# A change to a kernel

A Trainium2 kernel in raw Bass. Each change is traced through the code before it is run; then its result is given, and at the end why.

## The inputs

From the reference program:

~~~python
D_MODEL = 1024
BATCH = 1
SEQ = 1024
DEPTH = 2
GRID_W = 64
CTX_LEN = 256
N_MOD = 6
EPS = 1e-6
ROPE_BASE = 10000.0
QBLK = 128
NEG_INF = -1e30
A_HEADS = 12
A_NOPE = 64
A_ROPE = 32
A_QK = A_NOPE + A_ROPE
A_V = 64
A_Q_LORA = 256
A_KV_LORA = 128
A_IN = A_Q_LORA + A_KV_LORA + A_ROPE
B_GROUPS = 4
B_GDIM = 64
B_WIDTH = B_GROUPS * B_GDIM
EVEN_IN = A_IN + B_WIDTH
EVEN_MIX = A_HEADS * A_V + B_WIDTH
C_HEADS = 12
C_KV_HEADS = 4
C_GROUP = C_HEADS // C_KV_HEADS
C_HDIM = 64
C_WINDOW = 128
C_QW = C_HEADS * C_HDIM
C_KW = C_KV_HEADS * C_HDIM
D_GROUPS = 4
D_GDIM = 64
D_WIDTH = D_GROUPS * D_GDIM
D_WINDOWS = (2, 4, 8, 16)
ODD_IN = C_QW + 2 * C_KW + D_WIDTH
ODD_MIX = C_QW + D_WIDTH
D_FF = 2816
CONV_W = 3
N_EVEN = (DEPTH + 1) // 2
N_ODD = DEPTH // 2
kernel_name = 'hybrid_mla_fnet_swa_pool_dit'
_drawn_inputs = setup_inputs
def setup_inputs(seed: int = 0) -> dict:
    key = jax.random.key(seed)
    ks = iter(jax.random.split(key, 32))
    D = D_MODEL
    def nrm(shape, scale):
        return jax.random.normal(next(ks), shape, jnp.float32) * scale
    def gain(shape):
        return 1.0 + nrm(shape, 0.02)
    return {
        'x': nrm((BATCH, SEQ, D), 1.0),
        'c': nrm((BATCH, D), 1.0),
        'ctx': nrm((BATCH, CTX_LEN, D), 1.0),
        'c_ctx': nrm((D,), 1.0),
        'mod_w': nrm((DEPTH, D, N_MOD * D), 0.5 * D ** -0.5),
        'mod_b': nrm((DEPTH, N_MOD * D), 0.01),
        'norm1_g': gain((DEPTH, D)),
        'norm2_g': gain((DEPTH, D)),
        'mla_w_in': nrm((N_EVEN, D, EVEN_IN), D ** -0.5),
        'mla_cq_g': gain((N_EVEN, A_Q_LORA)),
        'mla_ckv_g': gain((N_EVEN, A_KV_LORA)),
        'mla_w_uq': nrm((N_EVEN, A_Q_LORA, A_HEADS * A_QK), A_Q_LORA ** -0.5),
        'mla_w_ukv': nrm((N_EVEN, A_KV_LORA, A_HEADS * (A_NOPE + A_V)), A_KV_LORA ** -0.5),
        'mla_q_g': gain((N_EVEN, A_QK)),
        'mla_k_g': gain((N_EVEN, A_QK)),
        'fnet_w': nrm((N_EVEN, B_GROUPS, B_GDIM, B_GDIM), B_GDIM ** -0.5),
        'even_w_out': nrm((N_EVEN, EVEN_MIX, D), EVEN_MIX ** -0.5),
        'win_w_in': nrm((N_ODD, D, ODD_IN), D ** -0.5),
        'win_q_g': gain((N_ODD, C_HDIM)),
        'win_k_g': gain((N_ODD, C_HDIM)),
        'win_sink': nrm((N_ODD, C_KV_HEADS, C_GROUP), 0.5),
        'pool_w': nrm((N_ODD, D_GROUPS, D_GDIM, D_GDIM), D_GDIM ** -0.5),
        'pool_scale': 0.5 + nrm((N_ODD, D_WIDTH), 0.1),
        'odd_w_out': nrm((N_ODD, ODD_MIX, D), ODD_MIX ** -0.5),
        'ffn_up': nrm((DEPTH, D, 2 * D_FF), D ** -0.5),
        'ffn_conv_w': nrm((DEPTH, CONV_W, 2 * D_FF), CONV_W ** -0.5),
        'ffn_conv_b': nrm((DEPTH, 2 * D_FF), 0.01),
        'ffn_down': nrm((DEPTH, D_FF, D), D_FF ** -0.5),
    }
def setup_inputs(seed=0):
    import zlib
    import numpy as np
    out = dict(_drawn_inputs(seed))
    spreads = {}
    factors = {'ctx': 3.727,
     'mod_b': 4.363,
     'norm1_g': 8.0,
     'norm2_g': 6.51,
     'mla_cq_g': 8.0,
     'mla_ckv_g': 8.0,
     'mla_q_g': 8.0,
     'mla_k_g': 8.0,
     'win_q_g': 8.0,
     'win_k_g': 8.0,
     'win_sink': 8.0,
     'pool_scale': 4.642,
     'ffn_conv_b': 8.0}
    for name, (base, spread) in spreads.items():
        noise = np.random.default_rng([zlib.crc32(name.encode()), seed]).standard_normal(out[name].shape)
        drawn = base * np.exp(spread * noise) if base else spread * noise
        out[name] = __import__('jax').numpy.asarray(drawn.astype(out[name].dtype))
    for name, factor in factors.items():
        out[name] = (out[name] * factor).astype(out[name].dtype)
    return out
~~~

## The kernel

This version passes the check below. Parts that the changes do not touch are left out, as marked.

~~~python
from contextlib import ExitStack, contextmanager
from itertools import count
import numpy as np
import concourse.bass as bass
from concourse import mybir
F32 = mybir.dt.float32
BF16 = mybir.dt.bfloat16
F32R = mybir.dt.float32r
ALU = mybir.AluOpType
ACT = mybir.ActivationFunctionType
AX_X = mybir.AxisListType.X
ds = bass.ds
P = 128
D = 1024
KT = D // P
SEQ, CTX = 1024, 256
T = SEQ + CTX
GRID_W = 64
# ... lines 19 to 27 left out
C_HEADS, C_KV, C_HD = 12, 4, 64
C_GROUP = C_HEADS // C_KV
# ... lines 30 to 38 left out
def constants():
# ... lines 40 to 61 left out
    def rope(dim):
        n = dim // 4
        inv = np.float32(10000.0) ** (-np.arange(n, dtype=np.float32) / np.float32(n))
        row, col = (t // GRID_W).astype(np.float32), (t % GRID_W).astype(np.float32)
# ... lines 66 to 90 left out
def program(nc, a, out):
    ctx = ExitStack()
    with ctx:
# ... lines 94 to 133 left out
        def input_and_mods(norm, rhs, take):
# ... lines 135 to 149 left out
            row = [big(at + 34 * KT, BANK), big(O_H + 4 * T, BANK)]
# ... lines 151 to 156 left out
            def steps(m, k):
                if m == 0:
                    return range(2 * k, 2 * k + 2)
                first = 2 * KT + (KT - 1) * (m - 1) + k - (k >= m)
                return range(first, min(first + (k != m - 1), LATER))
            with ExitStack() as c2:
# ... lines 163 to 199 left out
                def _(pool):
                    pool.memset(sil, 0.0).then_inc(s["zero"], 1)
                @block.scalar
                def _(act):
# ... lines 204 to 208 left out
                    def rows(g):
# ... lines 210 to 212 left out
                        act.activation(row[g % 2], ps(MB[g], BANK), ACT.Copy).then_inc(s["rowc"], 1)
                    act.wait_ge(s["in"], 16)
                    act.wait_ge(s["zero"], 1)
# ... lines 216 to 230 left out
                def _(pe):
# ... lines 232 to 236 left out
                    def turn(g):
# ... lines 238 to 240 left out
                        for q in range(4):
                            mm = pe.matmul(ps(CB, 32)[:, 8 * q:8 * q + 8], row[g % 2][:, q * P:(q + 1) * P],
# ... lines 243 to 252 left out
                    for m in range(TILES):
# ... lines 254 to 259 left out
                        for k in range(KT):
# ... lines 261 to 270 left out
                            for i in steps(m, k):
# ... lines 272 to 325 left out
        def split_norm(tag, layer, which, n, uh, ul, lnb, tt1, end=ARENA):
            chunks = [c for c in CH if c[0] < n]
            streams = [x for x in STREAMS if x[0] < n]
            s = {n_: nc.alloc_semaphore(tag + n_) for n_ in ("sq", "sum", "acc", "ln", "rinv", "t", "uh", "ul")}
            acc = big(end - T, T)
            sq = [big(end - (4 - b) * T, T) for b in range(2)]
            tt = [acc, tt1]
            class parts:
                sems = s
                halves = uh, ul
                def square(act, k):
# ... lines 337 to 340 left out
                    act.activation((acc if k == 0 else sq[k % 2])[:, :n], X[:, k, 0:n], ACT.Square)\
                        .then_inc(s["sq"], 1)
# ... lines 343 to 360 left out
                def add(dve, k):
                    dve.wait_ge(s["sq"], k + 1)
                    if k >= 2:
                        dve.wait_ge(s["sum"], k - 1)
                    dve.tensor_tensor(acc[:, :n], acc[:, :n], sq[k % 2][:, :n], ALU.add).then_inc(s["sum"], 1)
# ... lines 366 to 386 left out
        class Chunked:
            def __init__(self, tag, layer, which, n, seq, u, sq, acc, tt, banks):
                self.s = {n_: nc.alloc_semaphore(tag + n_) for n_ in ("sq", "sum", "acc", "ln", "rinv", "t", "uh", "ul")}
# ... lines 390 to 394 left out
                self.sq = [big(off, T) for off in sq]
# ... lines 396 to 401 left out
            def square(self, act, i):
# ... lines 403 to 407 left out
                act.activation((self.sq[i % 2] if m else self.acc)[:, lo:hi], X[:, m, lo:hi], ACT.Square)\
                    .then_inc(self.s["sq"], 1)
            def add(self, dve, i):
# ... lines 411 to 413 left out
                dve.wait_ge(self.s["sq"], i + 1)
                if self.adds(i) > 1:
                    dve.wait_ge(self.s["sum"], self.adds(i) - 1)
                dve.tensor_tensor(self.acc[:, lo:hi], self.acc[:, lo:hi], self.sq[i % 2][:, lo:hi], ALU.add)\
# ... lines 418 to 740 left out
            names = {n_: [nc.alloc_semaphore(tag + n_)] * 2 for n_ in ("hi", "lo")}
# ... lines 742 to 746 left out
        def ffn(layer, n, norm, ahead, after=None, nxt=None, stored=None):
# ... lines 748 to 753 left out
            with ExitStack() as c2:
# ... lines 755 to 779 left out
                EARLY = 5
# ... lines 781 to 801 left out
                def _(sp):
# ... lines 803 to 808 left out
                    def group(g, before, after):
                        for place in (1, 2, 3, 4):
# ... lines 811 to 814 left out
                            if (place < 4 or after) and (before or place >= TILES):
# ... lines 816 to 833 left out
                def _(pool):
                    for m in range(1, KT if after else 0):
                        after.add(pool, m)
                @block.tensor
                def _(pe):
                    def three(targets, wh, wl, first, final):
                        for p_, w_ in enumerate((wh, wh, wl)):
                            for bank, xh, xl in targets:
                                x_ = xl if p_ == 1 else xh
                                mm = pe.matmul(ps(bank, x_.shape[-1]), w_, x_, start=first and p_ == 0, stop=final and p_ == 2)
# ... lines 844 to 858 left out
                    def first():
                        def one(c, place, k):
                            norm.ready(pe, c, k)
                            mm = three(u(k, [(c, UPB[place] + c)]), Wh[place][:, k, :], Wl[place][:, k, :],
                                       k == 0, k == KT - 1)
                            if (c, k) == (NC - 1, KT - 1):
                                mm.then_inc(s["up"], 1)
                        def totals():
                            for later in range(1, NC):
                                norm.total(pe, later)
                        if TILES == 2:
                            for place in range(2):
                                split(0, place)
                            for k in range(KT):
                                for place in range(2):
                                    one(0, place, k)
                                if k == 3:
                                    totals()
                        for c in range(TILES - 1, NC):
                            for place in range(2):
                                if c == 0:
                                    split(0, place)
                                for k in range(KT):
                                    one(c, place, k)
                                    if (c, place, k) == (0, 0, 3):
                                        totals()
                        split(0, 2)
                        for c, bank in THIRD:
                            if c == 2:
                                pe.wait_ge(s["conv"], 1)
                            for k in range(KT):
                                mm = three(u(k, [(c, bank)]), Wh[0][:, k, :], Wl[0][:, k, :], k == 0, k == KT - 1)
                        mm.then_inc(s["up"], 1)
# ... lines 892 to 905 left out
                    def tail():
# ... lines 907 to 912 left out
                        for r, (m, c) in enumerate(by_chunk[:EARLY]):
                            part(TB[r], m, c, 0, True, False)
                        for r, (m, c) in enumerate(by_chunk):
# ... lines 916 to 918 left out
                            if r == EARLY:
# ... lines 920 to 922 left out
                            if r >= EARLY:
                                part(TB[r % len(TB)], m, c, 0, True, False)
                            part(TB[r % len(TB)], m, c, 1, False, True).then_inc(s["y"], 1)
                            if after and (m, c) == (1, 1):
                                after.total(pe, 0)
                    def group(g, before, after):
# ... lines 929 to 933 left out
                        else:
                            first()
# ... lines 936 to 938 left out
                def _(act):
# ... lines 940 to 967 left out
                    def tail():
# ... lines 969 to 978 left out
                        if after:
                            for m in range(KT):
                                act.wait_ge(s["acc"], NO * LAST + m + 1)
                                after.square(act, m)
                                if m in (3, 6):
                                    nxt.high(act, m // 6)
                            after.inverse(act, 0)
                            after.high(act, 0, 0, 4)
                    def group(g, before, after):
# ... lines 988 to 1004 left out
                        if after:
# ... lines 1006 to 1023 left out
                def _(dve):
# ... lines 1025 to 1070 left out
                    def tail():
# ... lines 1072 to 1096 left out
                        if not after:
# ... lines 1098 to 1106 left out
                        after.apply(dve, 0, lambda k: nth(KT + 2 + k), 0, 4)
                        for r in range(KT + 6, NO):
                            nth(r)
                    def group(g, before, after):
# ... lines 1111 to 1126 left out
                        if after:
# ... lines 1128 to 1142 left out
        O_H = O_MIX + KT * T
# ... lines 1144 to 1156 left out
        def latents_and_fourier():
# ... lines 1158 to 1164 left out
            sq = take(2, T)
# ... lines 1166 to 1180 left out
            with ExitStack() as c2:
                s = {n: sem("lf_" + n) for n in
                     ("w", "df", "dc", "sq", "acc", "ln", "rinv", "u", "v", "vc", "zero", "eo", "fw", "fwc",
# ... lines 1184 to 1192 left out
                def _(pool):
                    pool.memset(O[:, :, 0:1], 0.0).then_inc(s["zero"], 1)
                @block.scalar
                def _(act):
                    act.preload_act_table_set("natural_log_exp_and_others")
                    n = 0
                    for i, (tiles, width, _) in enumerate(parts):
                        for t_ in tiles:
                            if n >= 2:
                                act.wait_ge(s["acc"], n - 1)
                            act.activation(sq[:, n % 2, :], H[:, t_, :], ACT.Square).then_inc(s["sq"], 1)
# ... lines 1204 to 1222 left out
                def _(pe):
# ... lines 1224 to 1229 left out
                    for i, (tiles, _, _) in enumerate(parts):
                        for t_ in tiles:
                            pe.wait_ge(s["sq"], n + 1)
                            for c, (lo, hi) in enumerate(CH):
                                mm = pe.matmul(ps(3 * i + c, hi - lo), ones, sq[:, n % 2, lo:hi],
# ... lines 1235 to 1239 left out
                    pe.wait_ge(s["zero"], 1)
# ... lines 1241 to 1332 left out
        def heads0():
# ... lines 1334 to 1343 left out
            qh, ql, kh, kl = [halves(kind) for kind in ("qh", "ql", "kh", "kl")]
# ... lines 1345 to 1352 left out
            raw, sq = [[Xf[:, rest + (2 * x + n) * BANK:rest + (2 * x + n + 1) * BANK] for n in range(2)] for x in range(2)]
# ... lines 1354 to 1361 left out
            qb = Uf[:, 7800:7800 + T // 2].bitcast(BF16)
            kb = Uf[:, 7800 + T // 2:7800 + T].bitcast(BF16)
# ... lines 1364 to 1373 left out
            with ExitStack() as c2:
                s = {n: sem("h0_" + n) for n in
                     ("tab", "w0", "w1", "one", "zero", "pad", "kr", "krc", "krt", "krm", "krp", "krs", "S", "P", "PV", "raw", "rawc",
                      "sq", "nt", "rt", "ln", "rinv", "t1", "ts", "ta", "out", "hi", "lo", "cast", "vs", "mx", "mc", "mn", "mrow",
# ... lines 1378 to 1382 left out
                def steps_at(v):
# ... lines 1384 to 1387 left out
                    return {17: [("max", 8)], 18: [("row", 0)]}.get(v, [])
# ... lines 1389 to 1405 left out
                def _(pool):
                    pool.memset(sk[0:64, :], 0.0).then_inc(s["zero"], 1)
                    pool.wait_ge(s["zero"], 1)
                    for n, x in enumerate((*kh, *kl, *qh, *ql)):
                        pool.memset(x[96:P, :].bitcast(F32), 0.0).then_inc(s["pad"], 1)
                        pool.wait_ge(s["pad"], n + 1)
                    for b in range(2):
                        pool.memset(kh[b][96:97, :].bitcast(F32), 1.0).then_inc(s["one"], 1)
                    pool.wait_ge(s["one"], 2)
# ... lines 1415 to 1417 left out
                    def cast(p, w):
                        lo, hi = CH[w % 3]
                        src, dst = (kh[p % 2], kb) if w < 3 else (qh[p % 2], qb)
                        if w == 0:
                            at_least(pool, "mx", NM * p)
                        pool.wait_ge(s["hi"], 6 * p + w + 1)
                        pool.tensor_copy(dst[0:A_QK, lo:hi], src[0:A_QK, lo:hi].bitcast(F32)).then_inc(s["cast"], 1)
                    def add(h, u):
# ... lines 1426 to 1430 left out
                        elif u < 10:
# ... lines 1432 to 1437 left out
                    for w in range(6):
                        cast(0, w)
                    for h in range(A_HEADS):
                        for u in range(1, NU):
                            if h < LAST and u == 2:
                                values(h + 1)
                            if h < LAST:
                                for w in {3: (0,), 4: (1, 2), 5: (3, 4), 6: (5,)}.get(u, ()):
                                    cast(h + 1, w)
                            add(h, u)
                @block.tensor
                def _(pe):
                    def three(out, b, keys, lo, hi):
                        pe.matmul(out, kh[b][:, keys], qh[b][:, lo:hi], start=True, stop=False)
                        pe.matmul(out, kh[b][:, keys], ql[b][:, lo:hi], start=False, stop=False)
                        return pe.matmul(out, kl[b][:, keys], qh[b][:, lo:hi], start=False, stop=True)
                    def qk(h, b, u):
                        for n in range(2):
                            i = 2 * u + n
                            if u < 10:
                                at_least(pe, "P", NS * h + i - 2)
                                if u == 0 and isinstance(h, int) and h == 0:
                                    pe.wait_ge(s["one"], 2)
# ... lines 1461 to 1500 left out
                    def project(p, b, use, w):
                        lo, hi = CH[w % 3]
                        if w == 0:
                            pe.wait_ge(s[f"w{b}"], 16 * use + 16)
                            at_least(pe, "sq", 6 * p)
                        elif w == 1:
                            at_least(pe, "fin", p - 1)
                        elif w == 5:
                            pe.wait_ge(s["sq"], 6 * p + 5)
                            pe.wait_ge(s["t1"], 2 * p + 2)
                        else:
                            pe.wait_ge(s["sq"], 6 * p + (w - 1 if w < 5 else w))
# ... lines 1513 to 1520 left out
                    def squares(p, w):
                        lo, hi = CH[w % 3]
                        pe.wait_ge(s["sq"], 6 * p + w + 1)
# ... lines 1524 to 1526 left out
                        src = sk[0:A_QK, lo:hi] if w < 3 else sq[w % 2][0:A_QK, :hi - lo]
                        pe.matmul(ps(NB[w % 2], hi - lo, slice(0, A_QK)), ones[0:A_QK, 0:A_QK], src,
                                  start=True, stop=True).then_inc(s["nt"], 1)
# ... lines 1530 to 1534 left out
                    def step(kind, n, p, b, use):
# ... lines 1536 to 1540 left out
                        if kind == "max" and n < 8:
                            if n == 0:
                                pe.wait_ge(s["cast"], 6 * p + 4)
                            if n == 4:
                                pe.wait_ge(s["cast"], 6 * p + 5)
                            for c, (lo, hi) in enumerate(CH):
                                if (n, c) == (0, 1):
                                    pe.wait_ge(s["out"], 6 * p + 5)
                                if (n, c) == (0, 2):
                                    continue
                                if (n, c) == (1, 0):
                                    pe.wait_ge(s["lo"], 6 * p + 5)
                                    pe.matmul(ps(MB[2], T - CH[2][0]), qb[0:A_QK, 0:P], kb[0:A_QK, CH[2][0]:T],
                                              start=True, stop=True).then_inc(s["mx"], 1)
                                at_least(pe, "mc", NM * p + max(3 * n + c - 2, 0))
                                pe.matmul(ps(MB[c], hi - lo), qb[0:A_QK, n * P:(n + 1) * P],
                                          kb[0:A_QK, lo:hi], start=True, stop=True).then_inc(s["mx"], 1)
                        if kind == "max" and n == 8:
                            pe.wait_ge(s["cast"], 6 * p + 6)
                            for c in range(2):
                                pe.wait_ge(s["mc"], NM * p + 3 * n + c - 2)
                                pe.matmul(ps(MB[c], CTX), qb[0:A_QK, SEQ + c * P:SEQ + (c + 1) * P],
                                          kb[0:A_QK, SEQ:T], start=True, stop=True).then_inc(s["mx"], 1)
                        if kind == "row":
                            pe.wait_ge(s["mn"], p + 1)
# ... lines 1566 to 1569 left out
                    def head(h, b, use, prep, before):
                        for u in range(NU):
                            if u + 1 < NU:
                                qk(h, b, u + 1)
                            elif prep:
# ... lines 1575 to 1577 left out
                            for v in (2 * u, 2 * u + 1):
                                if v % 2:
                                    pv(h, b, u)
                                for one in steps_at(v) if prep else []:
                                    step(*one, h + 1, 1 - b, use)
                    pe.wait_ge(s["tab"], 16)
                    for c, (lo, hi) in enumerate(CH):
                        pe.wait_ge(s["kr"], 1)
                        pe.wait_ge(s["zero"], 1)
# ... lines 1587 to 1591 left out
                    for u in range(NU):
                        for one in steps_of(u):
                            step(*one, 0, 0, 0)
# ... lines 1595 to 1603 left out
                def _(act):
                    def project(p, w):
# ... lines 1606 to 1608 left out
                        if w < 3:
# ... lines 1610 to 1612 left out
                            act.activation(sk[0:64, lo:hi], ps(PB[w], n, slice(0, 64)), ACT.Square).then_inc(s["sq"], 1)
                        else:
                            at_least(act, "nt", 6 * p + w - 1)
# ... lines 1616 to 1619 left out
                            act.activation(sq[w % 2][0:96, :n], ps(PB[w], n, slice(0, 96)), ACT.Square)\
                                .then_inc(s["sq"], 1)
                    def inverse(p, w):
                        lo, hi = CH[w % 3]
                        n = hi - lo
                        act.wait_ge(s["nt"], 6 * p + w + 1)
# ... lines 1626 to 1631 left out
                    def high(p, b, w):
                        lo, hi = CH[w % 3]
                        act.wait_ge(s["out"], 6 * p + w + 1)
                        if isinstance(p, int) and p < 2 and w == 0:
                            act.wait_ge(s["pad"], 8)
                        act.activation((kh if w < 3 else qh)[b][0:96, lo:hi], ps(NB[w % 2], hi - lo, slice(0, 96)), ACT.Copy)\
                            .then_inc(s["hi"], 1)
                    def step(kind, n, p, b):
# ... lines 1640 to 1646 left out
                        if kind == "row":
# ... lines 1648 to 1666 left out
                    def head(h, b, prep, before):
                        for u in range(NU):
                            if u + 1 < NU:
                                exps(h, b, u + 1)
                            elif prep:
# ... lines 1672 to 1674 left out
                            if prep:
                                for one in steps_of(u):
                                    step(*one, h + 1, 1 - b)
# ... lines 1678 to 1681 left out
                    act.wait_ge(s["zero"], 1)
# ... lines 1683 to 1687 left out
                    for u in range(NU):
                        for one in steps_of(u):
                            step(*one, 0, 0)
# ... lines 1691 to 1698 left out
                def _(dve):
# ... lines 1700 to 1734 left out
                    def turn(p, w):
                        lo, hi = CH[w % 3]
                        n = hi - lo
                        dve.wait_ge(s["sq"], 6 * p + w + 1)
# ... lines 1739 to 1742 left out
                    def low(p, b, w):
                        lo, hi = CH[w % 3]
                        h_, l_ = (kh, kl) if w < 3 else (qh, ql)
# ... lines 1746 to 1748 left out
                    def step(kind, n, p, b):
# ... lines 1750 to 1755 left out
                        if kind == "max":
                            for c, (lo, hi) in enumerate(CH if n < 8 else CH[2:] * 2):
                                r = 3 * n + c
                                dve.wait_ge(s["mx"], NM * p + r + 1)
                                if r == 0:
                                    at_least(dve, "mn", p)
                                dve.reduce_max(mc[:, r:r + 1], ps(MB[c], hi - lo), AX_X).then_inc(s["mc"], 1)
                        if kind == "row":
# ... lines 1764 to 1767 left out
                            dve.tensor_scalar(mcb[:, 8:10], mc[:, 24:26], -1.0, None, ALU.mult).then_inc(s["mn"], 1)
# ... lines 1769 to 1779 left out
                    def steps(p, b):
                        for u in range(NU):
                            for one in steps_of(u):
                                step(*one, p, b)
                    steps(0, 0)
                    steps(1, 1)
                    with dve.Fori(0, 5) as i:
                        finish(2 * i, i, 0)
                        steps(2 * i + 2, 0)
                        finish(2 * i + 1, i, 1)
                        steps(2 * i + 3, 1)
# ... lines 1791 to 1813 left out
        ffn(0, T, norm0, ahead0, after=norm10, nxt=ahead1)
# ... lines 1815 to 1891 left out
        def heads1():
# ... lines 1893 to 1902 left out
            QS = 4
            qh, ql = halves("qh", QS, SEQ), halves("ql", QS, SEQ)
# ... lines 1905 to 1907 left out
            ks, kh = halves("ks", 2, T), halves("kh", 2, T)
            acc = [plain(SEQ) for _ in range(2)]
            qb = [plain(SEQ // 2).bitcast(BF16) for _ in range(C_GROUP)]
            kb = [plain(T // 2).bitcast(BF16) for _ in range(2)]
            mc = plain(C_GROUP * 8)
            mcb = plain(C_GROUP * 4).bitcast(BF16)
            s8 = plain(C_HEADS)
            sq = [QK1[:, 1:4:2, SEQ:T], acc[1][:, 0:BANK].rearrange("p (a b) -> p a b", b=CTX)]
            early_b = [acc[0][:, 256 * n:256 * n + 256].bitcast(BF16) for n in range(3)]
            stages = [(place("h1_stage_h", take(2, CTX), 2, CTX),
                       place("h1_stage_l", O_QK1, KT, T)[:, 5:8:2, SEQ:T])]
            for b in range(3):
                stages.append([place(f"h1_stage_{kind}{b}", at_pr[b] + n * BANK, 2, CTX) for n, kind in enumerate("hl")])
# ... lines 1921 to 1934 stand in the diff
            slots = {}
            def at(pair, side, kind, *what):
                slots.setdefault((max(pair, UPFRONT), side if pair >= 0 else 0), []).append((kind, *what))
            def product(pair, G, w):
                at(pair - 1, 1 if pair > 1 else 0, "sq", G, w)
                at(pair - 1, 1 if pair > 1 else 0, "tn", G, w)
                at(pair, 0, "nt", G, w)
                at(pair, 1, "ro", G, w)
# ... lines 1943 to 1952 stand in the diff
                at(row, 0, "mn", G, jj)
                at(row, 1, "row", G, jj)
            EARLY = [(0, 0), (0, 1), (1, 0), (1, 1), (2, 1), (3, 0), (3, 1), (4, 0)]
            STEADY = [(0, 0), (0, 1), (1, 0), (2, 0), (2, 1), (3, 0), (3, 1), (4, 0)]
# ... lines 1957 to 1970 stand in the diff
                plan(G)
            def steps(pair, side):
                return slots.get((pair, side), [])
            with ExitStack() as c2:
                s = {n: sem("h1_" + n) for n in
                     ("tab0", "tab1", "one", "zero", "pad", "s8", "S", "P", "PV", "sq", "nt", "ln", "rinv",
                      "t1", "ts", "ta", "out", "hi", "lo", "moved", "cast", "rounded", "mx", "mc", "mn", "mrow", "mr", "o", "es",
# ... lines 1978 to 1982 left out
                def head(n):
                    return n // C_GROUP, JS[n % C_GROUP]
                def banks(G, w):
                    return FREE.get(NW * G + w, (NB, TB))
                def max_bank(G, jj, qt):
                    return 2 if (G, jj) == (0, 0) and qt % 2 else RB
                def queries(G, j):
                    return (C_GROUP * G + JS.index(j)) % QS
                def moves(G, w):
                    t_, c = prods[w]
                    b, lo, hi = G % 2, *CH[c]
                    top, bottom = slice(0, 64), slice(64, P)
                    first, second = [], []
                    def query(j, rows_):
                        n = queries(G, j)
                        first.extend((qh[n][half, lo:hi], rows_) for half in (top, bottom))
                        second.append((ql[n][top, lo:hi], rows_))
                    if t_ == 0:
                        first.extend(((ks[b][bottom, lo:hi], bottom), (kh[b][top, lo:hi], bottom)))
# ... lines 2002 to 2007 left out
                    return first, second
                def rounding(G, w):
                    t_, c = prods[w]
                    lo, hi = CH[c]
                    dsts = [(kb[G % 2], 64)] + [(qb[2], 0)] * (c < 2) if t_ == 0 else [(qb[0], 0), (qb[1], 64)]
                    return [(x[0:64, lo:hi], rounded_in(NW * G + w)[r:r + 64, 0:hi - lo]) for x, r in dsts]
                def rounded(q):
                    return 16 * sum(len(rounding(*divmod(n, NW))) for n in range(q))
                def moved(q):
                    return 16 * sum(len(part) for n in range(q) for part in moves(*divmod(n, NW)))
                def staged(G, w):
                    return stages[w + 1 if G == 0 and w < 3 else 0]
                def square_in(q):
                    return sq[q % 2 if q < 4 else 0]
# ... lines 2022 to 2026 left out
                    return x[:, 0:m // CTX, :]
                def in_halves(x):
                    return x.rearrange("p (a b) -> p a b", b=CTX)
                @block.sync
                def _(sp):
                    for c in range(2):
# ... lines 2033 to 2039 stand in the diff
                            m = CH[prods[w][1]][1] - CH[prods[w][1]][0]
                            at_least(sp, "S", 2 * NU * (C_GROUP * G + (-3 if w < 3 else -1)))
                            first, second = moves(G, w)
                            stage_h, stage_l = staged(G, w)
                            sp.wait_ge(s["hi"], q + 1)
                            for dst, rows_ in first:
# ... lines 2046 to 2052 stand in the diff
                            sp.wait_ge(s["lo"], q + 1)
# ... lines 2054 to 2074 stand in the diff
                        pool.wait_ge(s["hi"], q + 1)
                        at_least(pool, "rounded", rounded(before(q)))
                        pool.tensor_copy(in_halves(rounded_in(q)[:, 0:m]), halved(staged(G, w)[0], m).bitcast(F32)).then_inc(s["cast"], 1)
                    def add(n, u):
                        ac, p = acc[n % 2], pr[u % 3]
                        pool.wait_ge(s["P"], 2 * NU * n + 2 * u + 2)
                        if u == 1:
                            at_least(pool, "bc", n - 1)
                            pool.tensor_tensor(ac.rearrange("p (a b) -> p a b", a=2), pr[0], p, ALU.add)\
                                .then_inc(s["ad"], 1)
                        for c in range(2 if u > 1 else 0):
                            _, q0, q1 = pairs[u][c]
                            pool.wait_ge(s["ad"], NA * n + 2 * u - 3 + c)
                            pool.tensor_tensor(ac[:, q0 * P:q1 * P], ac[:, q0 * P:q1 * P], p[:, c, 0:(q1 - q0) * P],
                                               ALU.add).then_inc(s["ad"], 1)
                    def casts(pair, side):
# ... lines 2091 to 2097 stand in the diff
                            casts(NU * n + u, 1)
                @block.tensor
                def _(pe):
                    done = {"nt": 0, "row": 0, "spread": 0, "max": 0}
                    def qk(n, u):
                        G, j = head(n)
                        for c, (kt, q0, q1) in enumerate(pairs[u]):
# ... lines 2105 to 2107 left out
                            if u == 0 and c == 0:
                                pe.wait_ge(s["mr"], n + 1)
                                pe.wait_ge(s["moved"], moved(NW * G + (3 if j == 2 else NW)))
# ... lines 2111 to 2115 left out
                            mm = pe.matmul(ps(i % 3, w), kh[G % 2][:, kt * P:(kt + 1) * P], ql[q][:, q0 * P:q1 * P],
# ... lines 2117 to 2138 left out
                    def spread(n):
                        at_least(pe, "out", done["nt"])
# ... lines 2141 to 2145 left out
                        for c in range(2):
                            mm = pe.matmul(ps(NB, BANK, slice(64 * c, 64 * c + 64)), ones[96:97, 0:64],
                                           ql[n % QS][96:97, c * BANK:(c + 1) * BANK].bitcast(F32), start=False, stop=True)
                        mm.then_inc(s["bc"], 1)
                        done["spread"] += 1
                    def norms(G, w):
                        t_, c = prods[w]
                        lo, hi = CH[c]
                        q = NW * G + w
                        pe.wait_ge(s["sq"], q + 1)
                        at_least(pe, "lo", q if q > 3 else max(q - 2, 0))
                        at_least(pe, "fin", done["spread"])
                        nb, tb = banks(G, w)
                        m = hi - lo
                        mm = pe.matmul(in_halves(ps(nb, m)), bones, halved(square_in(q), m), start=True, stop=True)
                        if c < 2:
                            mm = pe.matmul(ps(tb, m), rot1[:, 1 - t_, :], QK1[:, 2 * G + t_, lo:hi],
                                           start=True, stop=True)
# ... lines 2164 to 2172 stand in the diff
                        at_least(pe, "mr", done["row"])
                        rb = max_bank(G, jj, qt)
                        q = qb[JS[jj]][:, qt * P:(qt + 1) * P]
                        k = kb[G % 2]
                        lo, hi = WIN[qt]
                        nk = (hi - lo) * P
                        pe.matmul(ps(rb, BANK)[:, CTX:BANK], q, k[:, SEQ:T], start=True, stop=True)
                        pe.matmul(ps(rb + 1, nk), q, k[:, lo * P:hi * P], start=True, stop=False)
                        if qt > 0:
                            mm = pe.matmul(ps(rb + 1, P), identb[:, :], maskb[:, 0, :], start=False, stop=(qt == 7))
                        if qt < 7:
# ... lines 2184 to 2186 left out
                    def rows(G, jj):
                        R = C_GROUP * G + jj
                        pe.wait_ge(s["mn"], R + 1)
                        at_least(pe, "mc", done["max"])
                        at_least(pe, "mr", R)
                        for m in range(8):
                            mm = pe.matmul(ps(RB + m // 4, BANK, slice(64, 65))[:, (m % 4) * P:(m % 4 + 1) * P],
                                           mcb[:, 8 * jj + m:8 * jj + m + 1], identb[:, :], start=True, stop=True)
                        mm.then_inc(s["mrow"], 1)
                        done["row"] += 1
                    def side(pair, which):
                        for kind, *what in steps(pair, which):
                            if kind == "nt":
                                norms(*what)
                            elif kind == "max":
                                maximum(*what)
                            elif kind == "row":
                                rows(*what)
                    side(UPFRONT, 0)
                    pe.wait_ge(s["one"], 2 + QS)
                    qk(0, 0)
                    for n in range(C_HEADS):
                        for u in range(NU):
                            if u + 1 < NU:
                                qk(n, u + 1)
                            elif n + 1 < C_HEADS:
# ... lines 2213 to 2221 left out
                def _(act):
                    done = {"rinv": 0, "rs": 0}
                    def square(G, w):
                        t_, c = prods[w]
                        lo, hi = CH[c]
                        q = NW * G + w
                        at_least(act, "nt", q - 1 if q < 4 else q)
                        act.activation(halved(square_in(q), hi - lo), in_halves(QK1[:, 2 * G + t_, lo:hi]), ACT.Square)\
                            .then_inc(s["sq"], 1)
                    def inverse(G, w):
                        lo, hi = CH[prods[w][1]]
                        m = hi - lo
                        q = NW * G + w
                        act.wait_ge(s["nt"], q + 1)
# ... lines 2236 to 2244 left out
                    def high(G, w):
                        m = CH[prods[w][1]][1] - CH[prods[w][1]][0]
                        q = NW * G + w
                        act.wait_ge(s["out"], q + 1)
                        at_least(act, "moved", moved(before(q)))
                        at_least(act, "cast", before(q))
                        act.activation(halved(staged(G, w)[0], m), in_halves(ps(banks(G, w)[1], m)), ACT.Copy)\
                            .then_inc(s["hi"], 1)
                    def row(G, jj):
                        act.wait_ge(s["mrow"], C_GROUP * G + jj + 1)
                        act.activation(ql[(C_GROUP * G + jj) % QS][64:65, :], PS[64:65, RB * BANK:RB * BANK + SEQ],
                                       ACT.Copy).then_inc(s["mr"], 1)
                    def side(pair, which):
                        for kind, *what in steps(pair, which):
                            if kind == "sq":
                                square(*what)
                            elif kind == "nt":
                                inverse(*what)
                            elif kind == "hi":
                                high(*what)
                            elif kind == "row":
                                row(*what)
# ... lines 2267 to 2287 left out
                    def end(n):
                        G, j = head(n)
                        h = C_GROUP * G + j
# ... lines 2291 to 2294 left out
                        act.activation(ql[n % QS][96:97, :], ql[n % QS][64:65, :].bitcast(F32), ACT.Exp, scale=C_SCALE,
                                       bias=sml[64:65, W_SINK + h:W_SINK + h + 1]).then_inc(s["es"], 1)
                    side(UPFRONT, 0)
                    attend(0, 0)
                    for n in range(C_HEADS):
                        for u in range(NU):
                            if u + 1 < NU:
                                attend(n, u + 1)
                            elif n + 1 < C_HEADS:
# ... lines 2304 to 2311 left out
                def _(dve):
                    def finish(n):
                        G, j = head(n)
                        h = C_GROUP * G + j
# ... lines 2316 to 2319 left out
                            op = dve.tensor_tensor(in_halves(MIX1[half, h // 2, c * BANK:(c + 1) * BANK]), osb[rows_],
                                                   in_halves(ps(NB, BANK, rows_)), ALU.mult)
                        op.then_inc(s["fin"], 1)
                    def turn(G, w):
                        t_, c = prods[w]
                        lo, hi = CH[c]
                        m = hi - lo
# ... lines 2327 to 2333 stand in the diff
                                                 in1=in_halves(rope[0][:, lo:hi]), op0=ALU.mult, op1=ALU.mult)\
                            .then_inc(s["t1"], 1)
                    def rotated(G, w):
                        t_, c = prods[w]
# ... lines 2338 to 2344 stand in the diff
                            at_least(dve, "lo", q)
                            dve.wait_ge(s["rinv"], q + 1)
                            dve.scalar_tensor_tensor(out=in_halves(ps(tb, m)), in0=in_halves(QK1[:, 2 * G + t_, lo:hi]),
                                                     scalar=sml[:, W_G1 + 1 - t_:W_G1 + 2 - t_], in1=norm_,
                                                     op0=ALU.mult, op1=ALU.mult).then_inc(s["out"], 1)
                            return
                        dve.wait_ge(s["nt"], q + 1)
# ... lines 2352 to 2359 left out
                    def low(G, w):
                        m = CH[prods[w][1]][1] - CH[prods[w][1]][0]
                        q = NW * G + w
# ... lines 2363 to 2367 left out
                    def maximum(G, jj, qt):
                        m = 8 * jj + qt
                        dve.wait_ge(s["mx"], 24 * G + m + 1)
                        if qt == 0:
                            at_least(dve, "mn", C_GROUP * (G - 1) + jj + 1)
                        lo, hi = WIN[qt]
                        rb = max_bank(G, jj, qt)
                        dve.reduce_max(mc[:, m:m + 1], PS[:, rb * BANK + CTX:(rb + 1) * BANK + (hi - lo) * P], AX_X)\
                            .then_inc(s["mc"], 1)
                    def negated(G, jj):
                        h = C_GROUP * G + JS[jj]
                        dve.wait_ge(s["mc"], 24 * G + 8 * (jj + 1))
                        at_least(dve, "mrow", C_GROUP * (G - 1) + jj + 1)
                        dve.tensor_scalar(mcb[:, 8 * jj:8 * jj + 8], mc[:, 8 * jj:8 * jj + 8], s8[:, h:h + 1], -1.0,
                                          ALU.max, ALU.mult).then_inc(s["mn"], 1)
                    def side(pair, which):
                        for kind, *what in steps(pair, which):
                            if kind == "tn":
                                turn(*what)
                            elif kind == "ro":
                                rotated(*what)
                            elif kind == "lo":
                                low(*what)
                            elif kind == "max":
                                maximum(*what)
                            elif kind == "mn":
                                negated(*what)
# ... lines 2395 to 2397 left out
                    side(UPFRONT, 0)
# ... lines 2399 to 2433 left out
def kernel(**inputs):
# ... lines 2435 to 2471 left out
    pad = np.zeros((D, 96), np.float32)
    z["w_in0"] = tiles(np.concatenate([w[:, :416], pad, w[:, 416:]], 1))
# ... lines 2474 to 2479 left out
    qs = w[:, :768].reshape(D, C_KV, C_GROUP, 64)
# ... lines 2481 to 2502 left out
~~~

## The check

Each version is built for the chip and then run in the instruction-level simulator with its race detector on. The run must end, and the outputs must be finite and agree with the reference within bounds. A version can fail by a data race, a semaphore race, a deadlock, NaN or inf, wrong values, a read of memory that it has not written, or a refusal by the build. The simulator fills memory that was never written with NaN and refuses most reads of bytes that still belong to an earlier tile. The race detector takes semaphore waits and drains, with what follows from them, as order. Queue order serves between TensorE's matmuls and transposes, except in the row-tile case below; on another engine it does not order a compute instruction's write after an earlier compute instruction's read, whatever the distance. It also counts as data races, when nothing orders them, two engines on one PSUM bank and 32-partition quadrant, reads included; two matmuls from different row tiles of one tiling mode into one bank and quadrant; and two Pool instructions in which different Q7 cores both read or both write the same 16 partitions, the cores being counted from each operand's start partition. A wait on an engine's compute instruction covers its earlier compute instructions. Most reads of SBUF or PSUM bytes last written under another tensor's name are refused, padding included.

## Change 1, to the kernel above

~~~diff
--- before.py
+++ after.py
@@ -1921,14 +1921,14 @@
             t1, lnb, osb = [X[:, 2 * b:2 * b + 2, SEQ:T] for b in range(3)]
             stage_b = X[:, 6, SEQ:T].bitcast(BF16)
             OB, RB, NB, TB = 3, 4, 6, 7
-            FREE = {1: (0, 1), 2: (2, 3)}
+            FREE = {1: (2, 3), 2: (0, 1)}
             WIN = [(max(t - 1, 0), min(t + 2, 8)) for t in range(8)]
             pairs = [[(8, 0, 4), (8, 4, 8)], [(9, 0, 4), (9, 4, 8)]]
             pairs += [[(t, *WIN[t]), (7 - t, *WIN[7 - t])] for t in range(4)]
             NU = len(pairs)
             NA = 9
             JS = [2, 0, 1]
-            prods = [(0, 0), (0, 1), (0, 2), (1, 0), (1, 1)]
+            prods = [(0, 0), (0, 2), (0, 1), (1, 0), (1, 1)]
             NW = len(prods)
             NP_ = NU * C_GROUP
             UPFRONT = -1
@@ -1943,10 +1943,23 @@
                 at(pair + 1, 0, "hi", G, w)
                 at(pair + 1, 1, "lo", G, w)
                 at(pair + 1, 1, "ca", G, w)
-            def upfront(n):
-                for kind, w in [("sq", 0), ("nt", 0), ("tn", 0)] + [(kind, w + d) for w in range(n) for kind, d in (
-                        ("ro", 0), ("sq", 1), ("nt", 1), ("tn", 1), ("hi", 0), ("lo", 0), ("ca", 0)) if w + d < n]:
-                    at(UPFRONT, 0, kind, 0, w)
+            def upfront():
+                def piece(w, *after):
+                    for kind, v in after + (("ro", w),) + (("tn", w + 1),) * (w < 3) + (("hi", w), ("lo", w), ("ca", w)):
+                        at(UPFRONT, 0, kind, 0, v)
+                def first(qts):
+                    for qt in qts:
+                        at(UPFRONT, 0, "max", 0, 0, qt)
+                for kind in ("sq", "nt", "tn"):
+                    at(UPFRONT, 0, kind, 0, 0)
+                for w in range(3):
+                    piece(w, ("sq", w + 1))
+                    at(UPFRONT, 0, "nt", 0, w + 1)
+                first(range(3))
+                piece(3)
+                first(range(3, 8))
+                at(UPFRONT, 0, "mn", 0, 0)
+                at(UPFRONT, 0, "row", 0, 0)
             def maxima(G, jj, places, row):
                 for t_, (pair, side) in enumerate(places):
                     at(pair, side, "max", G, jj, t_)
@@ -1957,14 +1970,16 @@
             def plan(G):
                 o = NP_ * G
                 if G == 0:
-                    upfront(NW - 1)
+                    upfront()
                     product(0, G, NW - 1)
                 else:
                     for w, r in enumerate((-15, -13, -10, -7, -3) if G == 1 else (-19, -15, -13, -7, -3)):
                         product(o + r, G, w)
                 for jj, r in enumerate((-8, -2, 4)):
-                    if G == 0 and jj < 2:
-                        maxima(G, jj, EARLY if jj else [(UPFRONT, 0)] * 8, 4 if jj else UPFRONT)
+                    if (G, jj) == (0, 0):
+                        continue
+                    if (G, jj) == (0, 1):
+                        maxima(G, jj, EARLY, 4)
                     else:
                         maxima(G, jj, [(o + r + d, side) for d, side in STEADY], o + r + 5)
             for G in range(C_KV):
@@ -2033,7 +2048,6 @@
                         for t_ in range(2):
                             sp.dma_start(rope[t_][:, c * BANK:(c + 1) * BANK], a["rope1"][:, t_, c * BANK:(c + 1) * BANK])\
                                 .then_inc(s[f"tab{c}"], 16)
-                    sp.wait_ge(s["one"], 2 + QS)
                     for G in range(C_KV):
                         for w in range(NW):
                             q = NW * G + w
@@ -2046,7 +2060,6 @@
                                 sp.dma_start(in_halves(dst).bitcast(F32), halved(stage_h[rows_], m).bitcast(F32))\
                                     .then_inc(s["moved"], 16)
                             sp.wait_ge(s["cast"], q + 1)
-                            sp.wait_ge(s["pad"], 2 + C_GROUP)
                             at_least(sp, "mx", 24 * (G - 1) + (8 if w < 3 else 24))
                             for dst, x in rounding(G, w):
                                 sp.dma_start(dst, x).then_inc(s["rounded"], 16)
@@ -2054,21 +2067,12 @@
                             for dst, rows_ in second:
                                 sp.dma_start(in_halves(dst).bitcast(F32), halved(stage_l[rows_], m).bitcast(F32))\
                                     .then_inc(s["moved"], 16)
+                            if q > 0:
+                                sp.wait_ge(s["rounded"], rounded(q + 1))
                             if q > 1:
-                                sp.wait_ge(s["rounded"], rounded(q + 1))
                                 sp.wait_ge(s["moved"], moved(q + 1))
                 @block.gpsimd
                 def _(pool):
-                    for b in range(2):
-                        pool.memset(kh[b][64:P, :].bitcast(F32), 0.0).then_inc(s["zero"], 1)
-                        pool.wait_ge(s["zero"], b + 1)
-                        pool.memset(kh[b][64:65, :].bitcast(F32), 1.0).then_inc(s["one"], 1)
-                    for x in (*kb, *qb):
-                        pool.memset(x[64:P, :], 0.0).then_inc(s["pad"], 1)
-                    for x in ql:
-                        pool.memset(x[64:P, :].bitcast(F32), 0.0).then_inc(s["one"], 1)
-                    pool.wait_ge(s["one"], 2 + QS)
-                    pool.wait_ge(s["pad"], 2 + C_GROUP)
                     def cast(G, w):
                         m = CH[prods[w][1]][1] - CH[prods[w][1]][0]
                         q = NW * G + w
@@ -2091,7 +2095,31 @@
                         for kind, *what in steps(pair, side):
                             if kind == "ca":
                                 cast(*what)
-                    casts(UPFRONT, 0)
+                    def keys(b):
+                        pool.memset(kh[b][64:P, :].bitcast(F32), 0.0).then_inc(s["zero"], 1)
+                        pool.wait_ge(s["zero"], b + 1)
+                        pool.memset(kh[b][64:65, :].bitcast(F32), 1.0).then_inc(s["one"], 1)
+                    def queries_pad(n):
+                        pool.memset(ql[n][64:P, :].bitcast(F32), 0.0).then_inc(s["one"], 1)
+                    for x in (kb[0], qb[2], qb[0], qb[1], kb[1]):
+                        pool.memset(x[64:P, :], 0.0).then_inc(s["pad"], 1)
+                    pool.wait_ge(s["pad"], 2 + C_GROUP)
+                    for kind, *what in steps(UPFRONT, 0):
+                        if kind == "ca":
+                            w = what[1]
+                            cast(*what)
+                            pool.wait_ge(s["cast"], w + 1)
+                            if w == 0:
+                                keys(0)
+                            elif w < 3:
+                                queries_pad(w - 1)
+                            if w < 3:
+                                pool.wait_ge(s["one"], w + 1)
+                    queries_pad(2)
+                    queries_pad(3)
+                    keys(1)
+                    pool.wait_ge(s["one"], 2 + QS)
+                    pool.wait_ge(s["pad"], 2 + C_GROUP)
                     for n in range(C_HEADS):
                         for u in range(NU):
                             add(n, u)
@@ -2164,9 +2192,9 @@
                         mm.then_inc(s["nt"], 1)
                         done["nt"] += 1
                     def maximum(G, jj, qt):
-                        pe.wait_ge(s["rounded"], rounded(NW * G + (3 if jj == 0 else 4 if qt < 4 else 5)))
+                        pe.wait_ge(s["rounded"], rounded(NW * G + (2 if jj == 0 and qt < 3 else 3 if jj == 0 else 4 if qt < 4 else 5)))
                         if (G, jj, qt) == (0, 0, 0):
-                            pe.wait_ge(s["lo"], 3)
+                            pe.wait_ge(s["lo"], 2)
                             pe.wait_ge(s["pad"], 2 + C_GROUP)
                         done["max"] += 1
                         at_least(pe, "mc", done["max"] - (2 if (G, jj) == (0, 0) else 1))
@@ -2327,7 +2355,7 @@
                         if c == 2:
                             return
                         at_least(dve, "out", NW * G + w)
-                        if NW * G + w < 2:
+                        if G == 0 and w < 3:
                             dve.wait_ge(s[f"tab{c}"], 32)
                         dve.scalar_tensor_tensor(out=halved(t1, m), in0=in_halves(QK1[:, 2 * G + t_, lo:hi]),
                                                  scalar=sml[:, W_G1 + 1 - t_:W_G1 + 2 - t_],
@@ -2338,7 +2366,7 @@
                         lo, hi = CH[c]
                         m = hi - lo
                         q = NW * G + w
-                        r = (NW - 1) * G + w - (w > 2)
+                        r = (NW - 1) * G + w - (w > 1)
                         nb, tb = banks(G, w)
                         norm_ = in_halves(ps(nb, m))
                         if c == 2:
~~~

### Trace

1. Hunks in order.
- `FREE` swaps: product q=1 takes banks (2,3), q=2 takes (0,1).
- `prods` becomes w0=(0,0), w1=(0,2), w2=(0,1), w3=(1,0), w4=(1,1).
- `upfront()` is written out, with max(0,0,·), `mn` and `row` placed inside it.
- `plan` skips (0,0) in the jj loop.
- SP loses its waits on `one` and `pad`, and waits on `rounded` from q=1.
- Pool's memsets are interleaved with the casts.
- PE `maximum` waits on `rounded` 2 or 3 products for jj=0, and on `lo` 2.
- `turn` waits on its table for G=0, w<3. `rotated` uses `w - (w > 1)`.

2. Upfront order by hand: sq0 nt0 tn0; sq1 ro0 tn1 hi0 lo0 ca0 nt1; sq2 ro1 tn2 hi1 lo1 ca1 nt2; sq3 ro2 tn3 hi2 lo2 ca2 nt3; max0-2; ro3 hi3 lo3 ca3; max3-7; mn; row. Then `product(0, G, 4)` adds sq4 and tn4 at the same slot, as `max(pair, UPFRONT)` is -1 side 0.

3. Is there a cycle?
- PE runs nt0..nt3; nt3 waits `lo` >= 1.
- ACT runs sq0, inv0, sq1, hi0, inv1, sq2, hi1, inv2, sq3, hi2, inv3, hi3, row, sq4. sq2 wants `nt` >= 1 and sq3 wants 2; both are past by then.
- DVE runs tn0, ro0, lo0, ro1, tn2, lo1, ro2, tn3, lo2, max0-2, ro3, lo3, max3-7, mn, tn4.
- max0 needs `rounded(2)`: SP with hi 2, cast 2, lo 2, all before DVE's first maximum.
- hi3 waits `out` 4, which is ro3, after max2; max2 needs `rounded(2)` only.
- max3 needs `rounded(3)`: hi 3, cast 3 and SP past q=1. lo2 precedes max0 on DVE.
- Pool's cast 3 waits hi 4, and nothing before max3 needs it.

Every wait points backward.

4. Indices of `t1`. `turn` returns at once for c==2, now w=1, so increments come from w=0,2,3,4. `r = 4G + w - (w > 1)` gives 0,1,2,3, which matches. For w=1 `rotated` returns inside `if c == 2` and its branch waits `lo` >= q=1 and `rinv` >= 2. lo0 stands before ro1 on DVE and inv1 needs PE's nt1. In later groups w=0 has pair o-15 and w=1 o-13, so lo of w=0 (pair o-14) comes before ro of w=1. tn2 waits `out` >= 2 and follows ro1. The rest of `rotated` and `inverse` is left out.

5. Tables: w=0 waits tab0 >= 32, w=2 waits tab1 >= 32, both DMAs of each. The old condition `< 2` would have missed w=2; the new one reaches it.

6. Do the maxima read rounded data in full? jj=0 uses qb[2] and kb. With `rounded(2)`, chunks 0 (columns 0:512) and 2 (1024:1280) have landed. qt=2 reads WIN (1,4), columns 128:512, inside chunk 0. qt=3 reads (2,5), needs chunk 1, and waits `rounded(3)`. qb[2] columns for qt 0-2 lie below 384. For jj=1, `4 if qt < 4 else 5` still matches w3=(1,0), w4=(1,1).

7. Could a later DMA's increments meet `rounded(2)` early? rounding q=0 and q=1 are in flight together, but SP's `if q > 0` wait keeps q=2's from being issued until both have fully arrived. The DMA page of the Trainium skill says that two DMAs sharing a semaphore can fill each other's counts; here SP itself waits for each waited total before it issues any later DMA on that semaphore. For `moved(3)`, SP waits `q > 1` before q=3 issues. `moved(1)` and `moved(2)` have no printed waiter; `before` is left out, though early products have stages of their own: stages[1], [2], [3].

8. PSUM. q=1 in banks 2,3 against odd qt maxima in banks 2 and 3: max1 writes them. PE's `pe.wait_ge(s["lo"], 2)` at qt=0 covers low(0,1), which itself follows hi1. So 2 is the right count under the new `FREE`. q=2 occupies 0,1, which maxima never touch. qk(0,0) writes banks by i%3: it waits `mr` >= 1, which comes through mrow, `mn` and DVE's order after lo2. q=3 in 6,7 waits `lo` >= 1, releasing q=0. max2 returns to banks 4,5: `mc` >= 1. `row` in bank 4,5 waits `mc` 8. No bank is shared unordered.

9. SP no longer waits for Pool's memsets. Bytes: memsets cover partitions 64:P of kh, ql, kb, qb. The DMAs write `kh[b][top]`, `ql[n][top]`, `x[0:64]` in the rounding, and qh and ks, which Pool does not touch. Disjoint partitions, so no write-write pair. The readers: maximum waits `pad` 5 before qt=0; qk waits `one` 2+QS=6, and increments are keys(0) 1, pads 0..3, keys(1): 6. Right.

10. Another writer into the padding is ACT's row(0,0), `ql[0][64:65]`. Previously SP's wait ordered it. Now queries_pad(0) comes after cast 1, and Pool waits `one` >= 2 before cast 2. Cast 2 raises `cast` to 3, SP waits it before rounding q=2, PE's max3 waits `rounded(3)`, then mx, mc, mn, mrow, row. That chain orders the memset before the row write. Row(0,1) into ql[1] comes at pair 4, and ql[2], ql[3] later; PE's wait on `one` 6 precedes qk(0,0) and what ACT does from it.

11. Pool cores. A memset at 64:P runs on cores 0-3, a cast over 128 partitions has cores 4-7 there, so each change between them needs a semaphore; the GPSIMD page says consecutive Pool instructions are no barrier between cores.
- Pads: five, waited to 5 before cast 0.
- cast 0, wait 1; kh memset, wait zero 1; one-row memset, wait `one` 1; cast 1.
- cast 1, wait 2; ql[0], wait 2. cast 2, wait 3; ql[1], wait 3.
- cast 3, wait 4; then ql[2], ql[3], kh[1], all from partition 64 on the same cores; zero 2 waited; `one` 6 waited before `add`.

Each crossing has its wait.

12. Buffers. sq4 uses sq[0], with `nt` >= 4. sq1 now holds 256 columns through `halved`. early_b in acc[0] is read by rounding DMAs; `add` for n=0 comes after P, hence after `rounded(3)`. The stages in pr are overwritten by attend(0,·) only after S from qk(0,0), which waited `moved(3)`.

13. Weighing: no fault is found. The riskiest access is ACT's row write to ql[0][64:65] after SP lost its wait; the chain of step 10, from cast 2 to row, closes it. Next is the early maximum over part of kb, closed by `rounded(2)` and SP's `q > 0` wait. The left-out lines of `rotated`, `inverse`, `before` and `rounded_in` remain a small doubt. The forecast is a pass.

Verdict before the run: it passes the check (chance of passing: 82 in 100).

### Result

The version passed the check. It also gave the right result on a Trainium2 chip.

## Why change 1 passed

A near version failed with a data race:

~~~text
RaceCondition: Serialization hazard (Pool instruction with Q7 core 0 writing SBUF partitions 64-79 then Pool instruction with Q7 core 4 writing SBUF partitions 64-79): the earlier instruction is Pool instruction #234 and engine Pool is only synchronized with Pool instructions through #229 when the current instruction issues; two Q7 cores both reading, or both writing, the same 16 SBUF partitions at the same time can corrupt data and hang the Pool engine (seen on trn2 hardware). Make the Pool engine wait for the earlier instruction's completion before it issues the current one.
Earlier instruction:
[cut]
~~~

From that version to this one:

~~~diff
--- before.py
+++ after.py
@@ -2068,6 +2068,7 @@
                                 sp.dma_start(in_halves(dst).bitcast(F32), halved(stage_l[rows_], m).bitcast(F32))\
                                     .then_inc(s["moved"], 16)
+                            if q > 0:
+                                sp.wait_ge(s["rounded"], rounded(q + 1))
                             if q > 1:
-                                sp.wait_ge(s["rounded"], rounded(q + 1))
                                 sp.wait_ge(s["moved"], moved(q + 1))
                 @block.gpsimd
@@ -2103,11 +2104,16 @@
                     for x in (kb[0], qb[2], qb[0], qb[1], kb[1]):
                         pool.memset(x[64:P, :], 0.0).then_inc(s["pad"], 1)
-                    ahead_ = {0: (keys, 0), 1: (queries_pad, 0), 2: (queries_pad, 1)}
+                    pool.wait_ge(s["pad"], 2 + C_GROUP)
                     for kind, *what in steps(UPFRONT, 0):
                         if kind == "ca":
+                            w = what[1]
                             cast(*what)
-                            if what[1] in ahead_:
-                                pad, n = ahead_[what[1]]
-                                pad(n)
+                            pool.wait_ge(s["cast"], w + 1)
+                            if w == 0:
+                                keys(0)
+                            elif w < 3:
+                                queries_pad(w - 1)
+                            if w < 3:
+                                pool.wait_ge(s["one"], w + 1)
                     queries_pad(2)
                     queries_pad(3)
~~~

The weakest place is Pool's interleaving of padding memsets with casts. A memset of `x[64:P, :]` starts at partition 64, so by the counting from the operand's start its core 0 holds partitions 64-79. A cast starts at partition 0, so its core 4 holds the same ones. The check states that rule, the message repeats it as seen on trn2 hardware, and the GPSIMD page says consecutive Pool instructions are no barrier between cores.

Here a wait stands at every crossing. `pool.wait_ge(s["pad"], 2 + C_GROUP)` (five) precedes the first cast. `pool.wait_ge(s["cast"], w + 1)` precedes each memset after a cast. `pool.wait_ge(s["one"], w + 1)` precedes the next cast. The kernel before the change did all its memsets first and waited for `one` and `pad` before any cast.

The near version lacked these three waits, one before its loop and two inside it. It also lacked SP's wait on `rounded` at q = 1, which comes too late to order a memset before the first cast. Its message names core 0 then core 4 on partitions 64-79, which in this code is a memset followed by a cast. The message as printed does not name the buffers. Likely the pair is the last of the five `pad` memsets and cast 0. Restoring only one of the waits is not run.

The trace in hindsight. The forecast was right. Step 11 decided it: it gives the core split at partitions 64:P and finds the wait at every crossing. Step 13 ranks the row write to `ql[0][64:65]` as riskiest, but step 11 had already closed the hazard that the near version met.

One false step: step 4's "In later groups w=0 has pair o-15 and w=1 o-13" holds only for G=1. For G=2 and 3 the offsets are -19 and -15, and lo of w=0 falls at o-18, still before ro of w=1, so its conclusion stands.

Steps 4, 7, 8 and 12 lean in part on left-out lines of `rotated`, `before`, `low` and `rounded_in`. The pass settles, for this version, the doubts of step 13 about them in the simulator, and the separate chip run gave the right result.

To carry over. When Pool work on operands starting at partition 64 is interleaved with Pool work on operands starting at 0, count the Q7 cores from each start and check for a completion wait at every change between the two, in both directions.
